# Rework of the FFN phase schedule: SP placed under code order, down-projection tail and finish carried into the next pass, and a PE broadcast for the last pass's layer-norm scale

A Trainium2 kernel in Tile, reviewed for correctness before it was run.

## The reference

~~~python
import jax, jax.numpy as jnp
from jax import lax
import numpy as np
D_MODEL = 1024
BATCH = 1
SEQ = 2048
DEPTH = 1
DEC_BATCH = 1
DEC_SEQ = 32
PAST_LEN = 512
CHUNK = 64
D_MIX = D_MODEL
W_GROUP = D_MIX // 4
POOL_WINDOWS = (2, 4, 8, 16)
N_POOL_GROUPS = len(POOL_WINDOWS)
POOL_GC = W_GROUP // N_POOL_GROUPS
POOL_HIST = max(POOL_WINDOWS) - 1
CONF_K = 31
SCONV_K = 3
MLP_CHUNK = 128
MLP_HEADS = 4
MLP_HD = W_GROUP // MLP_HEADS
D_IN = 8 * W_GROUP
D_FF = ((-(-8 * D_MODEL // 3) + 255) // 256) * 256
EPS = 1e-6
kernel_name = "hybrid_streaming_encoder_step"
def rms_norm(x, g):
    xf = x.astype(jnp.float32)
    y = xf * lax.rsqrt(jnp.mean(xf * xf, axis=-1, keepdims=True) + EPS)
    return (y * g.astype(jnp.float32)).astype(x.dtype)
def causal_depthwise(xh, w):
    return lax.conv_general_dilated(
        xh, w[:, None, :].astype(xh.dtype), (1,), 'VALID',
        dimension_numbers=('NWC', 'WIO', 'NWC'), feature_group_count=xh.shape[-1])
def pool_mixer(xh, start_pos, w_pool, scale):
    B, T, C = xh.shape
    L = T - POOL_HIST
    xf = xh.astype(jnp.float32)
    cs = jnp.concatenate([jnp.zeros((B, 1, C), jnp.float32), jnp.cumsum(xf, axis=1)], axis=1)
    pos = start_pos + jnp.arange(L)
    outs = []
    for g, w in enumerate(POOL_WINDOWS):
        sl = slice(g * POOL_GC, (g + 1) * POOL_GC)
        s = cs[:, POOL_HIST + 1:POOL_HIST + 1 + L, sl] - cs[:, POOL_HIST + 1 - w:POOL_HIST + 1 - w + L, sl]
        cnt = jnp.minimum(w, pos + 1).astype(jnp.float32)
        outs.append(s / cnt[None, :, None] - xf[:, POOL_HIST:, sl])
    p = jnp.stack(outs, axis=2)
    y = jnp.einsum('blgc,gcd->blgd', p, w_pool.astype(jnp.float32)).reshape(B, L, C)
    y = y * scale.astype(jnp.float32)
    return y.astype(xh.dtype), xh[:, -POOL_HIST:]
def conformer_conv(a, gate, hist, w_dw, b_dw, ln_g, ln_b):
    z = a * jax.nn.sigmoid(gate)
    zh = jnp.concatenate([hist.astype(z.dtype), z], axis=1)
    c = (causal_depthwise(zh, w_dw) + b_dw).astype(jnp.float32)
    mu = jnp.mean(c, axis=-1, keepdims=True)
    var = jnp.mean(jnp.square(c - mu), axis=-1, keepdims=True)
    n = (c - mu) * lax.rsqrt(var + EPS) * ln_g.astype(jnp.float32) + ln_b.astype(jnp.float32)
    return jax.nn.silu(n).astype(a.dtype), zh[:, -(CONF_K - 1):]
def short_conv(xs, bg, cg, hist, w):
    z = cg * xs
    zh = jnp.concatenate([hist.astype(z.dtype), z], axis=1)
    return bg * causal_depthwise(zh, w), zh[:, -(SCONV_K - 1):]
def chunk_mlp(u, v, w_s, b_s):
    B, L, C = v.shape
    Lc = min(L, MLP_CHUNK)
    n = L // Lc
    ws = w_s[:, :Lc, :Lc] * jnp.tril(jnp.ones((Lc, Lc), w_s.dtype))
    vr = v.reshape(B, n, Lc, MLP_HEADS, MLP_HD)
    mixed = jnp.einsum('hij,bnjhd->bnihd', ws, vr) + b_s[:, :Lc].T[None, None, :, :, None]
    return u * mixed.reshape(B, L, C).astype(u.dtype)
def run_trunk(x, start_pos, pool_h, conv_h, sc_h, g_mix, w_in, w_pool, pool_scale,
              w_conf_dw, b_conf_dw, conf_ln_g, conf_ln_b, w_sconv, w_s, b_s, w_out,
              g_ffn, w_gate, w_up, w_down, g_final):
    B = x.shape[0]
    new_pool, new_conv, new_sc, new_v = [], [], [], []
    for l in range(DEPTH):
        if pool_h is None:
            ph = jnp.zeros((B, POOL_HIST, W_GROUP), x.dtype)
            ch = jnp.zeros((B, CONF_K - 1, W_GROUP), x.dtype)
            sh = jnp.zeros((B, SCONV_K - 1, W_GROUP), x.dtype)
        else:
            ph, ch, sh = pool_h[l].astype(x.dtype), conv_h[l], sc_h[l]
        h = rms_norm(x, g_mix[l])
        p = jnp.einsum('bld,de->ble', h, w_in[l])
        seg = [p[..., i * W_GROUP:(i + 1) * W_GROUP] for i in range(8)]
        ya, ph_new = pool_mixer(jnp.concatenate([ph, seg[0]], axis=1), start_pos, w_pool[l], pool_scale[l])
        yb, ch_new = conformer_conv(seg[1], seg[2], ch, w_conf_dw[l], b_conf_dw[l], conf_ln_g[l], conf_ln_b[l])
        yc, sh_new = short_conv(seg[3], seg[4], seg[5], sh, w_sconv[l])
        yd = chunk_mlp(seg[6], seg[7], w_s[l], b_s[l])
        mix = jnp.concatenate([ya, yb, yc, yd], axis=-1)
        x = x + jnp.einsum('ble,ed->bld', mix, w_out[l])
        f = rms_norm(x, g_ffn[l])
        hid = jax.nn.silu(jnp.einsum('bld,df->blf', f, w_gate[l])) * jnp.einsum('bld,df->blf', f, w_up[l])
        x = x + jnp.einsum('blf,fd->bld', hid, w_down[l])
        new_pool.append(ph_new)
        new_conv.append(ch_new)
        new_sc.append(sh_new)
        new_v.append(seg[7])
    y = rms_norm(x, g_final)
    return y, jnp.stack(new_pool), jnp.stack(new_conv), jnp.stack(new_sc), jnp.stack(new_v)
def setup_inputs(seed: int = 0) -> dict:
    key = jax.random.key(seed)
    ks = jax.random.split(key, 24)
    nrm = lambda k, s, sc: jax.random.normal(k, s, jnp.float32) * sc
    return {
        "x_prompt": nrm(ks[0], (BATCH, SEQ, D_MODEL), 1.0),
        "x_sample": nrm(ks[1], (DEC_BATCH, DEC_SEQ, D_MODEL), 1.0),
        "state_pool": nrm(ks[2], (DEPTH, DEC_BATCH, POOL_HIST, W_GROUP), 1.0),
        "state_conv": nrm(ks[3], (DEPTH, DEC_BATCH, CONF_K - 1, W_GROUP), 0.5),
        "state_short_conv": nrm(ks[4], (DEPTH, DEC_BATCH, SCONV_K - 1, W_GROUP), 0.5),
        "g_mix": 1.0 + nrm(ks[5], (DEPTH, D_MODEL), 0.1),
        "w_in": nrm(ks[6], (DEPTH, D_MODEL, D_IN), D_MODEL ** -0.5),
        "w_pool": nrm(ks[7], (DEPTH, N_POOL_GROUPS, POOL_GC, POOL_GC), POOL_GC ** -0.5),
        "pool_scale": 1.0 + nrm(ks[8], (DEPTH, W_GROUP), 0.1),
        "w_conf_dw": nrm(ks[9], (DEPTH, CONF_K, W_GROUP), CONF_K ** -0.5),
        "b_conf_dw": nrm(ks[10], (DEPTH, W_GROUP), 0.02),
        "conf_ln_g": 1.0 + nrm(ks[11], (DEPTH, W_GROUP), 0.1),
        "conf_ln_b": nrm(ks[12], (DEPTH, W_GROUP), 0.02),
        "w_sconv": nrm(ks[13], (DEPTH, SCONV_K, W_GROUP), SCONV_K ** -0.5),
        "w_s": nrm(ks[14], (DEPTH, MLP_HEADS, MLP_CHUNK, MLP_CHUNK), MLP_CHUNK ** -0.5),
        "b_s": 1.0 + nrm(ks[15], (DEPTH, MLP_HEADS, MLP_CHUNK), 0.1),
        "w_out": nrm(ks[16], (DEPTH, D_MIX, D_MODEL), D_MIX ** -0.5),
        "g_ffn": 1.0 + nrm(ks[17], (DEPTH, D_MODEL), 0.1),
        "w_gate": nrm(ks[18], (DEPTH, D_MODEL, D_FF), D_MODEL ** -0.5),
        "w_up": nrm(ks[19], (DEPTH, D_MODEL, D_FF), D_MODEL ** -0.5),
        "w_down": nrm(ks[20], (DEPTH, D_FF, D_MODEL), D_FF ** -0.5),
        "g_final": 1.0 + nrm(ks[21], (D_MODEL,), 0.1),
    }
def reference(x_prompt, x_sample, state_pool, state_conv, state_short_conv, g_mix, w_in,
              w_pool, pool_scale, w_conf_dw, b_conf_dw, conf_ln_g, conf_ln_b, w_sconv,
              w_s, b_s, w_out, g_ffn, w_gate, w_up, w_down, g_final):
    assert x_sample.shape[1] <= CHUNK
    weights = (g_mix, w_in, w_pool, pool_scale, w_conf_dw, b_conf_dw, conf_ln_g, conf_ln_b,
               w_sconv, w_s, b_s, w_out, g_ffn, w_gate, w_up, w_down, g_final)
    y_prompt, pool_p, conv_p, sc_p, _ = run_trunk(x_prompt, 0, None, None, None, *weights)
    y_sample, pool_s, conv_s, sc_s, v_s = run_trunk(
        x_sample, PAST_LEN, state_pool, state_conv, state_short_conv, *weights)
    return (y_prompt, y_sample, pool_p, pool_s, conv_p, conv_s, sc_p, sc_s, v_s)
_drawn_inputs = setup_inputs
def setup_inputs(seed=0):
    import zlib
    import numpy as np
    out = dict(_drawn_inputs(seed))
    spreads = {}
    factors = {'b_conf_dw': 5.712, 'conf_ln_b': 8.0}
    for name, (base, spread) in spreads.items():
        noise = np.random.default_rng([zlib.crc32(name.encode()), seed]).standard_normal(out[name].shape)
        drawn = base * np.exp(spread * noise) if base else spread * noise
        out[name] = __import__('jax').numpy.asarray(drawn.astype(out[name].dtype))
    for name, factor in factors.items():
        out[name] = (out[name] * factor).astype(out[name].dtype)
    return out
~~~

## The kernel before

This version passed the check below.

Parts that the change does not touch are left out, as marked.

~~~python
from contextlib import ExitStack
import concourse.bass as bass
import concourse.tile as tile
from concourse import mybir
from concourse._compat import with_exitstack
F32 = mybir.dt.float32
F32R = mybir.dt.float32r
AF = mybir.ActivationFunctionType
ALU = mybir.AluOpType
P = 128
D = 1024
KT = D // P
T_PROMPT = 2048
T_SAMPLE = 32
T = T_PROMPT + T_SAMPLE
C = 416
NCH = T // C
TB = 104
NTB = C // TB
NIN = 16
DFF = 2816
NFB = DFF // P
EPS = 1e-6
FCH = (348, 348, 346, 346, 346, 346)
FO = tuple(sum(FCH[:i]) for i in range(len(FCH)))
FN = 348
FTB = 116
FNB = FN // FTB
FPASSES = ((0, 1), (2, 3), (4, 5))
NG = NFB // 2
H = KT // 2
ORDER = ("p1", "p5", "p7", "p6", "p2", "p3", "p4")
LEAD = 4
LAG = 3
MANUAL = {mybir.EngineType.DVE, mybir.EngineType.PE}
PASSES = ((0,), (1, 2), (3, 4))
HV = 96
WINDOWS = (2, 4, 8, 16)
OFF = {}
# ... lines 40 to 46 left out
NPAR = _o
# ... lines 48 to 65 left out
def trunk_kernel(ctx: ExitStack, tc: tile.TileContext, a):
    nc = tc.nc
    PSUM = bass.MemoryType.PSUM
    ctx.enter_context(tc.manual_schedule(engines=MANUAL))
    const = ctx.enter_context(tc.tile_pool(name="const", bufs=1))
    bigp = ctx.enter_context(tc.tile_pool(name="bigp", bufs=NCH))
    rowp = ctx.enter_context(tc.tile_pool(name="rowp", bufs=2))
    dramp = ctx.enter_context(tc.tile_pool(name="dramp", bufs=2, space=bass.MemoryType.DRAM))
    ps_mm = ctx.enter_context(tc.tile_pool(name="ps_mm", bufs=5, space=PSUM))
    ps_ax = ctx.enter_context(tc.tile_pool(name="ps_ax", bufs=3, space=PSUM))
    mixers = ExitStack()
    hlp = mixers.enter_context(tc.tile_pool(name="hlp", bufs=4))
    wts = mixers.enter_context(tc.tile_pool(name="wts", bufs=3))
    par = const.tile([P, NPAR], F32, name="par")
# ... lines 80 to 82 left out
    ident = const.tile([P, P], F32, name="ident")
# ... lines 84 to 88 left out
    ones = const.tile([P, P], F32, name="ones")
    nc.gpsimd.memset(ones, 1.0)
    mhalf = const.tile([P, NTB], F32, name="mhalf")
    nc.vector.memset(mhalf, -0.5)
    idle = ps_ax.tile([P, 512], F32, tag="ax", name="idle")
    for _ in range(8):
        nc.tensor.matmul(idle[:, :P], ones, ones, start=True, stop=True)
    warm = const.tile([P, NTB], F32, name="warm")
    nc.scalar.activation(out=warm, in_=mhalf, func=AF.Square)
    def row(name):
        return rowp.tile([P, C], F32, tag="row", name=name, bufs=6)
    def weight(pool, src, lo_eng, cuts=1, between=None, raw=None):
        hi = pool.tile([P, KT, P], F32R, tag="whi", name="whi")
        lo = pool.tile([P, KT, P], F32R, tag="wlo", name="wlo")
        hf, lf = (t.rearrange("p k m -> p (k m)") for t in (hi, lo))
        if raw is None:
            raw = wts.tile([P, D], F32, tag="raw", name="raw", bufs=2)
# ... lines 106 to 114 left out
    def sum_tok(ssum):
        tok = ps_ax.tile([P, 512], F32, tag="ax", name="tok")
# ... lines 117 to 121 left out
    def rsqrt_of(toks, scale, n=NTB, rt=None):
        ms = rowp.tile([P, NTB], F32, tag="ms", name="ms")
# ... lines 124 to 129 left out
        if rt is None:
            rt = rowp.tile([P, NTB], F32, tag="rt", name="rt", bufs=6)
        nc.gpsimd.tensor_tensor(out=rt[:TB, :n], in0=ms[:TB, :n], in1=mhalf[:TB, :n], op=ALU.pow)
        return rt
    def diagonal(rt, n=NTB):
        dg = row("dg")
        nc.vector.tensor_mul(
# ... lines 137 to 141 left out
    def spread(rt, n=NTB, dg=None):
        dg = diagonal(rt, n) if dg is None else dg
        rb = ps_ax.tile([P, 512], F32, tag="ax", name="rb")
        nc.tensor.matmul(rb[:, : n * TB], ones[:TB], dg[:TB, : n * TB], start=True, stop=True)
        return rb
    def spread_far(rt):
        line = dramp.tile([NTB, TB], F32, tag="line", name="line")
# ... lines 149 to 200 left out
    WAIT, LATE, DONE = object(), object(), object()
    debt = [0.0]
    def fill(budget):
        budget -= debt[0]
        late = []
# ... lines 206 to 216 left out
        while budget > 0 and spare:
            step = next(spare[0], DONE)
            if step is DONE:
                spare.pop(0)
            elif step is WAIT:
                break
            else:
                budget -= step
        for g in late:
            while (step := next(g, DONE)) is not WAIT:
                if step is DONE:
                    ahead.remove(g)
                    break
                budget -= step
        debt[0] = max(-budget, 0.0)
    made = {}
    def need(*names):
        for name in names:
            for _ in made[name]:
                pass
    def start(name, gen, spot=None):
        made[name] = gen
        ahead.insert(len(ahead) if spot is None else spot, gen)
    def behind(*names):
        while any(made[name].gi_frame for name in names):
            yield WAIT
    mh = {}
    def mixed_parts(c):
        hi = hlp.tile([P, KT, C], F32R, tag="hl", name="mhi")
        lo = hlp.tile([P, KT, C], F32R, tag="hl", name="mlo")
# ... lines 247 to 259 left out
        x2[c] = bigp.tile([P, KT, C], F32, tag="big", name="x2")
        nc.sync.dma_start(out=x2[c], in_=a["x"][c])
    x2d = dramp.tile([P, KT, T], F32, tag="x2d", name="x2d", bufs=1)
    rline = dramp.tile([NCH * NTB, TB], F32, tag="rline", name="rline", bufs=1)
    whole = set()
    def ffn_stats(c):
        acc = row("ssum")
        for ks in (range(6), range(6, KT)):
            while ks[0] and c not in whole:
                yield WAIT
            nc.sync.dma_start(
                out=x2d[:, ks[0] : ks[-1] + 1, c * C : (c + 1) * C], in_=x2[c][:, ks[0] : ks[-1] + 1]
            )
            for k in ks:
                sq = acc if k == 0 else row("sq")
                nc.scalar.activation(out=sq, in_=x2[c][:, k], func=AF.Square)
                if k:
# ... lines 277 to 283 left out
        yield WAIT
        nc.sync.dma_start(out=rline[c * NTB : (c + 1) * NTB].rearrange("j q -> q j"), in_=rt[:TB])
    def scales(r, t, n):
        nc.sync.dma_start(
            out=r[:, :n], in_=rline.rearrange("(o j) q -> o (j q)", o=1)[:, t : t + n].broadcast_to([P, n])
        )
    def w_out_pass(p, then=()):
        chunks = PASSES[p]
        order = (4, 5, 6, 7, 0, 1, 2, 3)
        for m0 in range(0, KT, 2):
            w = {m: ktiles(weight(wts, a["w_out"][m], nc.gpsimd)) for m in (m0, m0 + 1)}
            for c in chunks:
                need(("mixed", c))
                for m in w:
                    ps = ps_mm.tile([P, 512], F32, tag="mm", name="ps")
                    product(ps[:, :C], [w[m][k] for k in order], [mh[c][k] for k in order])
                    if (c, m) in then:
                        then[c, m]()
                    fill(3.7)
                    nc.vector.tensor_add(out=x2[c][:, m], in0=ps[:, :C], in1=x2[c][:, m])
            yield
    with ExitStack() as st:
        mconst = st.enter_context(tc.tile_pool(name="mconst", bufs=1, side="right"))
        segp = st.enter_context(tc.tile_pool(name="segp", bufs=1, side="right"))
        wpool = mconst.tile([P, 2, P], F32, name="wpool")
        wst = mconst.tile([P, 4, P], F32, name="wst")
        bsb = mconst.tile([P, 2, P], F32, name="bsb")
        def load_mixer_consts():
# ... lines 312 to 314 left out
            nc.gpsimd.affine_select(
                out=wst, in_=wst, compare_op=ALU.is_ge, fill=0.0, base=0,
                pattern=[[0, 4], [1, P]], channel_multiplier=-1,
            )
        rfirst = mconst.tile([P, C], F32, name="rfirst")
        def first_h():
            xr = bigp.tile([P, KT, C], F32, tag="big", name="xr")
            hi = hlp.tile([P, KT, C], F32R, tag="hl", name="hi")
            lo = hlp.tile([P, KT, C], F32R, tag="hl", name="lo")
            w = {}
            for m in (14, 15):
                w[m] = [wts.tile([P, KT, P], F32R, tag=t, name=t) for t in ("whi", "wlo")]
                w[m].append(wts.tile([P, D], F32, tag="raw", name="raw", bufs=2))
            def split(m, q, lo_eng):
# ... lines 329 to 334 left out
                )
            with tc.manual_schedule(engines={mybir.EngineType.Activation}):
                for q in range(KT // 2):
                    split(14, q, nc.gpsimd)
                    for o in ([slice(0, 1), slice(1, 2)] if q == 0 else [slice(2 * q, 2 * q + 2)]):
                        nc.sync.dma_start(out=xr[:, o], in_=a["x"][0, :, o])
                    for k in (2 * q, 2 * q + 1):
# ... lines 342 to 349 left out
        def rows_from_dram(c):
            def x(k):
                xk = segp.tile([P, C], F32, tag="x", name="xk", bufs=3)
# ... lines 353 to 357 left out
        def plain(out, ps, c):
            if c == 0:
                times_r(out, ps, c)
            else:
                nc.scalar.copy(out=out, in_=ps)
        prev = {}
        def halo(buf, name, h, p):
            n0, n1 = tail(p)
            if p == 0:
                nc.gpsimd.memset(buf[:, :, :h], 0.0)
            else:
                nc.gpsimd.tensor_copy(out=buf[:, :, :h], in_=prev[name])
            if n1 and name in a:
                nc.scalar.dma_start(out=buf[:, :, h + n0 : h + n0 + h], in_=a[name])
        def keep(buf, name, h, p):
            if p + 1 < len(PASSES):
                n0, _ = tail(p)
                prev[name] = segp.tile([P, 2, h], F32, tag="keep_" + name, name="keep")
# ... lines 376 to 385 left out
        def project(p, h, *ms, w=None, pre=(), then=()):
# ... lines 387 to 390 left out
            for c in PASSES[p]:
                if c:
                    need(("h", c))
                for m in ms:
                    if (c, m) in pre:
                        ps = pre[c, m]
                    else:
                        ps = ps_mm.tile([P, 512], F32, tag="mm", name="ps")
                        product(ps[:, :C], w[m], h[c])
                        if (c, m) in then:
                            then[c, m]()
                        fill(2.8 if p == 0 else 3.7)
                    yield c, m, ps[:, :C]
        def in_v(p, products):
            chunks = PASSES[p]
            n0, n1 = tail(p)
            v = segp.tile([P, 2, HV + width(p, 0)], F32, tag="seg", name="v", bufs=2)
# ... lines 408 to 415 left out
            for c in chunks:
                mix[c] = bigp.tile([P, KT, C], F32, tag="big", name="mix")
            start(("spatial", p), spatial(p, v))
        def in_short(p, h):
            need(("spatial", 2) if p == 2 else ("pooling", p - 1)) if p else None
            zs = segp.tile([P, 2, width(p, 2)], F32, tag="seg", name="zs", bufs=2)
            halo(zs, "short", 2, p)
# ... lines 423 to 456 left out
        def in_glu(p, h, **pre):
            if p > 1:
                need(*(("normed", c) for c in PASSES[p - 2]))
            if p:
                need(("taps", p - 1))
            z = segp.tile([P, 2, width(p, 30)], F32, tag="z", name="z")
            halo(z, "conv", 30, p)
            for t in range(2):
                for c, m, ps in project(p, h, 4 + t, 2 + t, **pre):
                    if m >= 4:
                        g = row("g")
                        if c == 0:
                            times_r(g, ps, c)
                            nc.scalar.activation(out=g, in_=g, func=AF.Sigmoid)
                            times_r(g, g, c)
                        else:
                            nc.scalar.activation(out=g, in_=ps, func=AF.Sigmoid)
                        continue
# ... lines 475 to 479 left out
            made["taps", p] = taps(p, z)
            spare.append(made["taps", p])
        def in_pool(p, h):
            need(("pooling", 1) if p == 2 else ("spatial", p))
            pz = segp.tile([P, 2, width(p, 15)], F32, tag="seg", name="pz", bufs=2)
            halo(pz, "pool", 15, p)
            for c, t, ps in project(p, h, 0, 1):
                for s, d, n in conv_pieces(p, 15, c):
                    if c == 0:
                        nc.vector.tensor_mul(
                            out=pz[:, t, s : s + n], in0=ps[:, d : d + n], in1=rfirst[:, d : d + n]
                        )
                    else:
                        nc.scalar.copy(out=pz[:, t, s : s + n], in_=ps[:, d : d + n])
            states(pz, "pool", 15, p)
            start(("pooling", p), pooling(p, pz))
        def in_gates(p, h, then=()):
            need(("short", p))
            for c, m, ps in project(p, h, 8, 9):
                o = mix[c][:, m - 4]
# ... lines 500 to 503 left out
        def spatial(p, v):
# ... lines 505 to 507 left out
            t0 = first // P * P
            while t0 < first + n0:
                i0, i1 = max(first - t0, 0), min(P, first + n0 - t0)
                todo.append((HV + t0 - first, i1, i0, t0 + i0 - first))
                t0 += P
            if n1:
                todo.append((HV + n0, n1, 0, n0))
            def turned(src, k, i0, dst):
                tp = ps_ax.tile([P, 512], F32, tag="ax", name="tp")
# ... lines 517 to 520 left out
                vt = segp.tile([P, 2 * P], F32, tag="vt", name="vt", bufs=2)
                nc.scalar.copy(out=vt[:k], in_=tp[:k, : 2 * P])
                return vt
            def mixed(vt, src, k, i0, dst):
                mx = ps_ax.tile([P, 2, 2, P], F32, tag="ax", name="mx")
# ... lines 526 to 532 left out
            def added(mx, src, k, i0, dst):
                n = k - i0
                done = 0
                while done < n:
                    c, o = PASSES[p][0] + (dst + done) // C, (dst + done) % C
                    m = min(n - done, C - o)
                    for j in range(2):
                        q = slice(64 * j, 64 * (j + 1))
# ... lines 541 to 550 left out
            vt = None
            for i in range(len(todo) + 1):
                mx = mixed(vt, *todo[i - 1]) if vt else None
                vt = turned(*todo[i]) if i < len(todo) else None
                yield LATE
                if mx:
# ... lines 557 to 559 left out
        def pooling(p, pz):
            late = None
            def multiply(c, t, cuts, lo, sa):
                ps = ps_ax.tile([P, 512], F32, tag="ax", name="pp")
# ... lines 564 to 568 left out
            for c in PASSES[p]:
# ... lines 570 to 572 left out
                for t in range(2):
                    x = pz[:, t, lo : lo + n]
                    sa = segp.tile([P, 30 + C], F32, tag="sum", name="sa", bufs=2)
                    sb = segp.tile([P, 30 + C], F32, tag="sumb", name="sb")
# ... lines 577 to 585 left out
                    fix = segp.tile([P, 15], F32, tag="fix", name="fix", bufs=2) if c == 0 else None
# ... lines 587 to 603 left out
        def taps(p, z):
            n = width(p, 30) - 30
            cost = 0.56 * n / C
            while p and any(made["normed", c].gi_frame for c in PASSES[p - 1]):
                yield WAIT
            cv = segp.tile([P, 2, 2 * C + 30], F32, tag="cv", name="cv")
# ... lines 610 to 623 left out
        def normed_silu(p, c, cv):
# ... lines 625 to 630 left out
            total = ps_ax.tile([P, 512], F32, tag="ax", name="total")
# ... lines 632 to 640 left out
            q0 = row("q0")
            q1 = row("q1")
            for t, q in enumerate((q0, q1)):
                for s, d, m in pcs:
                    nc.scalar.activation(out=q[:, d : d + m], in_=cv[:, t, s : s + m], func=AF.Square)
            nc.gpsimd.tensor_add(out=q0, in0=q0, in1=q1)
            yield WAIT
            yield WAIT
            tok = sum_tok(q0)
            yield LATE
            rt = rsqrt_of([tok], 1.0 / 256.0)
            yield WAIT
            rb = spread_far(rt)
            yield WAIT
            yield WAIT
            for t in range(2):
                for s, d, m in pcs:
                    nc.vector.tensor_mul(
                        out=cv[:, t, s : s + m], in0=rb[:, d : d + m], in1=cv[:, t, s : s + m]
                    )
                    nc.scalar.activation(
                        out=mix[c][:, 2 + t, d : d + m], in_=cv[:, t, s : s + m], func=AF.Silu,
                        bias=col("ln_b", t), scale=col("ln_g", t),
                    )
                yield 0.5
        h = {}
        rt = {}
        def stats(c):
            rt[c] = rowp.tile([P, NTB], F32, tag="rt", name="rt", bufs=6)
            for js in ((0, 1, 2), (3,)):
                xt = bigp.tile([P, KT * C], F32, tag="big", name="xt")
                for i, j in enumerate(js):
                    nc.sync.dma_start(out=xt[:TB, i * D : (i + 1) * D], in_=a["xt"][c, j])
                for i, j in enumerate(js):
                    xj = xt[:TB, i * D : (i + 1) * D]
                    nc.scalar.activation(out=xj, in_=xj, func=AF.Square, accum_out=rt[c][:TB, j : j + 1])
# ... lines 677 to 679 left out
        def normed(c):
            need(("stats", c))
            r = spread_far(rt[c])
            yield WAIT
            yield WAIT
            hi = hlp.tile([P, KT, C], F32R, tag="hl", name="hi")
            lo = hlp.tile([P, KT, C], F32R, tag="hl", name="lo")
# ... lines 687 to 689 left out
        raw = bigp.tile([P, KT * C], F32, tag="big", name="raw")
# ... lines 691 to 695 left out
        for ms in ((14, 15), (4,), (2,)):
            for m in ms:
                pre[0, m] = ps_mm.tile([P, 512], F32, tag="mm", name="ps")
            for k in range(KT):
                for m in ms:
                    product(
                        pre[0, m][:, :C], w[m][k : k + 1], h[0][k : k + 1], start=k == 0, stop=k == KT - 1
                    )
        dg = diagonal(rt[0])
        w[5] = ktiles(weight(wts, a["w_in"][5], nc.vector, 2))
        load_mixer_consts()
        rb = spread(rt[0], NTB, dg)
        nc.scalar.copy(out=rfirst, in_=rb[:, :C])
        in_v(0, project(0, h, 14, 15, w=w, pre=pre))
        start(("stats", 1), stats(1))
# ... lines 711 to 714 left out
        in_pool(0, h)
        in_gates(0, h, {(0, 12): lambda: start(("h", 2), normed(2), 0)})
        in_v(1, project(1, h, 14, 15))
        start(("stats", 3), stats(3))
# ... lines 719 to 721 left out
        in_glu(1, h)
        need(("pooling", 0), ("normed", 0), ("stats", 3), ("stats", 4))
        in_gates(1, h, {
            (1, 13): lambda: (start(("mixed", 0), mixed_parts(0), 0), start(("h", 3), normed(3), 0)),
        })
        for _ in w_out_pass(0, {(0, 5): lambda: start(("h", 4), normed(4), 0)}):
            pass
        in_v(2, project(2, h, 14, 15))
# ... lines 730 to 732 left out
        whole.add(0)
        start(("fstats", 0), ffn_stats(0))
        need(("pooling", 1), ("normed", 1), ("normed", 2))
        in_gates(2, h, {
            (3, 13): lambda: start(("mixed", 1), mixed_parts(1), 0),
            (4, 13): lambda: start(("mixed", 2), mixed_parts(2), 0),
        })
        for i, _ in enumerate(w_out_pass(1, {
            (1, 7): lambda: start(("mixed", 3), mixed_parts(3), 0),
            (2, 7): lambda: start(("mixed", 4), mixed_parts(4), 0),
        })):
            if i == 2:
                need(("taps", 2), ("normed", 3), ("normed", 4), ("pooling", 2))
    wgt = ctx.enter_context(tc.tile_pool(name="wgt", bufs=5, side="right", reuse_waits="tile"))
    td = {
        (p, name): dramp.tile([P, H * FN], F32, tag="td_%d_%s" % (p, name), name="td", bufs=1)
        for p in range(len(FPASSES)) for name in ORDER
        if p or name not in ("p1", "p5")
    }
    late = None
    def rows_in(t, p):
        n = FCH[FPASSES[p][0]]
        return t[:, : H * n].rearrange("p (k n) -> p k n", n=n)
    def sums_of(p):
        chunks = FPASSES[p]
        n = FCH[chunks[0]]
        yield from behind(*(
            ("fstats", c) for c in sorted({t // C for c in chunks for t in (FO[c], FO[c] + FCH[c] - 1)})
        ))
        r = []
        for c in chunks:
            r.append(late.tile([P, FN], F32, tag="rs", name="rs", bufs=2))
# ... lines 765 to 776 left out
        for kk in range(H):
# ... lines 778 to 806 left out
            yield 0.55
    f = [{} for _ in FPASSES]
    def place(p, name):
        pool, tag, bufs = {"p1": (wgt, "p1", 1), "p5": (wgt, "p5", 1)}.get(name, (bigp, "big", NCH))
        t = pool.tile([P, 2, H * FN], F32R, tag=tag, name="f_" + name, bufs=bufs)
# ... lines 812 to 814 left out
    def part(p, name):
        n = FCH[FPASSES[p][0]]
        hi, lo = place(p, name)
        nc.sync.dma_start(out=lo[:, : H * n].bitcast(F32), in_=td[p, name][:, : H * n])
# ... lines 819 to 823 left out
    def first_operands():
        n = FN
        yield from behind(("fstats", 0), ("fstats", 1))
        r = {}
        for c in (0, 1):
# ... lines 829 to 867 left out
    def weight_parts(src, tag="w", width=H, **bufs):
        hi = wgt.tile([P, width, P], F32R, tag=tag + "hi", name="whi", **bufs)
        lo = wgt.tile([P, width, P], F32R, tag=tag + "lo", name="wlo", **bufs)
# ... lines 871 to 874 left out
    def operands(src, g, first=False):
# ... lines 876 to 878 left out
        def raw():
            return late.tile([P, H * P], F32, tag="raw", name="raw", bufs=5)
        quads = ((0, 0), (1, 0), (1, 1), (0, 1))
        if first:
            pair = [wts.tile([P, D], F32, tag="raw", name="raw", bufs=2) for _ in range(2)]
            outs = [t[:, i * H * P : (i + 1) * H * P] for t in pair for i in range(2)]
        else:
            outs = [raw() for _ in quads]
        a11, a21, a22, a12 = (raw_of(*q, o) for q, o in zip(quads, outs))
        yield None
        s1 = wgt.tile([P, H * P], F32, tag="sum", name="sum", bufs=2)
        s3 = wgt.tile([P, H * P], F32, tag="sum", name="sum", bufs=2)
# ... lines 891 to 904 left out
    class Ahead:
        def __init__(self):
            self.blocks = [(src, g) for _ in FPASSES for g in range(NG) for src in ("w_gate", "w_up")]
            self.gens = {}
            self.done = {}
            self.made = 0
        def load(self, i):
            if i < len(self.blocks) and i not in self.gens:
                self.gens[i] = operands(*self.blocks[i], first=i == 0)
                next(self.gens[i])
        def upto(self, step):
            while self.made <= step and self.made < 7 * len(self.blocks):
                i = self.made // 7
                self.load(i)
                made = next(self.gens[i])
                self.done[self.made] = made if made else next(self.gens[i])
                self.made += 1
                if self.made % 7 == 4:
                    self.load(i + 1)
        def take(self, step):
            self.upto(step + LEAD)
            return self.done.pop(step)
    wq = Ahead()
    first_c, last_c = PASSES[1], PASSES[2]
    for c in first_c:
        whole.add(c)
        start(("fstats", c), ffn_stats(c))
    start(("first", 0), first_operands(), 1)
    stage = {}
    for i, _ in enumerate(w_out_pass(2, {
        (3, 6): lambda: start(("fstats", 3), ffn_stats(3)),
        (4, 6): lambda: (whole.add(3), start(("fstats", 4), ffn_stats(4))),
    })):
        if i == 1:
            need(("first", 0))
            for name in ("p7", "p6"):
                stage[name] = part(0, name)
                next(stage[name])
        if i == 2:
            wq.upto(2)
    whole.add(4)
    for name in ("p7", "p6"):
        for _ in stage[name]:
            pass
    mixers.close()
    ctx.enter_context(
        tc.manual_schedule(engines={mybir.EngineType.Pool, mybir.EngineType.Activation})
    )
    late = ctx.enter_context(tc.tile_pool(name="late", bufs=1, reuse_waits="tile"))
    def rowf(name):
        return late.tile([P, FN], F32, tag="rowf", name=name, bufs=8)
    def wide(w, x, n, ps, start, stop):
        whi, wlo = w
        xhi, xlo = x
        more = dict(skip_group_check=True)
        for k in range(H):
            nc.tensor.matmul(ps, whi[:, k], xhi[:, k, :n], start=start and k == 0, stop=False, **more)
            nc.tensor.matmul(ps, wlo[:, k], xhi[:, k, :n], start=False, stop=False, **more)
            nc.tensor.matmul(ps, whi[:, k], xlo[:, k, :n], start=False, stop=stop and k == H - 1, **more)
    xs = {}
    downs = []
    step = [0]
    due = [0.0]
    def down(c, m, w, hid):
        n = FCH[c]
        ps = ps_ax.tile([P, 512], F32, tag="ax", name="pd")[:, :n]
        for i, ((whi, wlo), (hhi, hlo)) in enumerate(zip(w, hid)):
            nc.tensor.matmul(ps, whi, hhi[:, :n], start=i == 0, stop=False)
            nc.tensor.matmul(ps, wlo, hhi[:, :n], start=False, stop=False)
            nc.tensor.matmul(ps, whi, hlo[:, :n], start=False, stop=i == 1)
        nc.vector.tensor_add(out=xs[c, m], in0=ps, in1=xs[c, m])
    def run_downs(k):
        for _ in range(min(k, len(downs))):
            downs.pop(0)[1]()
    def beside():
        due[0] += 16 / 14
        while due[0] >= 1 and downs and downs[0][0] <= step[0]:
            run_downs(1)
            due[0] -= 1
        due[0] = min(due[0], 2.0 if len(downs) > 12 else 1.0)
    budget = [1.0]
    def block(p, evac, after=lambda k: None):
        n = FCH[FPASSES[p][0]]
        bank = {}
        def form(name, b, fresh=True, less=0.0):
            if fresh:
                bank[b] = ps_mm.tile([P, 512], F32, tag="mm", name="pw")[:, :n]
            w = wq.take(step[0])
            wide(w, f[p][name], n, bank[b], fresh, True)
            fill(budget[0] - less)
        def then():
            beside()
            after(step[0] % 7)
            step[0] += 1
        form("p1", "a")
        r1 = rowf("r1")[:, :n]
        nc.scalar.copy(out=r1, in_=bank["a"])
        then()
        form("p5", "d")
        then()
        form("p7", "e")
        then()
        form("p6", "b", less=0.4)
        u2 = rowf("u2")[:, :n]
        nc.vector.tensor_add(out=u2, in0=bank["b"], in1=r1)
# ... lines 1010 to 1022 left out
    def ffn_pair(p, g, before, after):
        n = FCH[FPASSES[p][0]]
        sg, hid = {}, {}
        def gate(q, ps, plus):
# ... lines 1027 to 1031 left out
            sg[q] = s
        def up(q, ps, plus):
            s = sg[q]
            if plus is not None:
                nc.vector.tensor_add(out=plus if q != (0, 1) else s2[:, :n], in0=ps, in1=plus)
                ps = plus if q != (0, 1) else s2[:, :n]
            nc.vector.tensor_mul(out=s, in0=ps, in1=s)
            hi = late.tile([P, FN], F32R, tag="hid", name="hhi", bufs=16)
            lo = late.tile([P, FN], F32R, tag="hid", name="hlo", bufs=16)
            nc.scalar.copy(out=hi[:, :n], in_=s)
            nc.vector.tensor_sub(out=lo[:, :n], in0=s, in1=hi[:, :n].bitcast(F32))
            hid[q] = hi, lo
        block(p, gate, before)
        s2 = rowf("u4")
        block(p, up, after)
        return hid
    def quarters(g):
        for q in range(H):
            w = []
            for i in range(2):
                raw = late.tile([P, 2 * P], F32, tag="rawd", name="raw", bufs=4)
                nc.sync.dma_start(out=raw, in_=a["w_down"][2 * g + i, :, 2 * q * P : 2 * (q + 1) * P])
                hi = late.tile([P, 2, P], F32R, tag="dhi", name="dhi", bufs=6)
                lo = late.tile([P, 2, P], F32R, tag="dlo", name="dlo", bufs=6)
                hf, lf = (t.rearrange("p k m -> p (k m)") for t in (hi, lo))
                nc.scalar.copy(out=hf, in_=raw)
                nc.gpsimd.tensor_sub(out=lf, in0=raw, in1=hf.bitcast(F32))
                w.append((hi, lo))
            yield w
    def down_later(p, g, hid, lag):
        gen = quarters(g)
        w = {0: next(gen)}
        def one(m, i):
            q = m // 2
            if m % 2 == 0 and i == 0 and q + 1 < H:
                w[q + 1] = next(gen)
            down(FPASSES[p][i], m, [(hi[:, m % 2], lo[:, m % 2]) for hi, lo in w[q]], [hid[0, i], hid[1, i]])
        for m in range(KT):
            for i in range(2):
                downs.append((step[0] + lag, lambda m=m, i=i: one(m, i)))
    def halves(g):
        w = []
        for h in range(2):
            w.append([])
            for i in range(2):
                raw = late.tile([P, H * P], F32, tag="raw", name="raw", bufs=5)
                nc.sync.dma_start(out=raw, in_=a["w_down"][2 * g + i, :, h * H * P : (h + 1) * H * P])
                w[-1].append(weight_parts(raw))
        return w
    def token_scales(toks):
        ms = rowp.tile([P, NTB], F32, tag="ms", name="ms")
        w = FNB // len(toks)
        for j, tok in enumerate(toks):
            nc.vector.tensor_scalar(
                out=ms[:FTB, j * w : (j + 1) * w], in0=tok, scalar1=1.0 / D, scalar2=EPS,
                op0=ALU.mult, op1=ALU.add,
            )
        rt = rowp.tile([P, NTB], F32, tag="rt", name="rt", bufs=6)
# ... lines 1090 to 1105 left out
    def finish(c, reload=None):
        n = FCH[c]
        acc = row("ssum")[:, :FN]
        full(acc, n)
        for k in range(KT):
            sq = acc if k == 0 else row("sq")
            nc.scalar.activation(out=sq[:, :n], in_=xs[c, k], func=AF.Square)
            if k:
                nc.vector.tensor_add(out=acc[:, :n], in0=acc[:, :n], in1=sq[:, :n])
                yield 0.55
        yield WAIT
        yield WAIT
        tok = ps_ax.tile([P, 512], F32, tag="ax", name="tok")
        for j in range(FNB):
            sums(tok[:FTB, j : j + 1], acc, j)
        yield LATE
        rt = token_scales([tok[:FTB, :FNB]])
        yield WAIT
        dg = spread_diagonal(rt)
        yield WAIT
        rb = ps_ax.tile([P, 512], F32, tag="ax", name="rb")
        nc.tensor.matmul(rb[:, :FN], ones[:FTB], dg[:FTB, :FN], start=True, stop=True)
        r = row("rs")
        nc.scalar.copy(out=r[:, :n], in_=rb[:, :n])
        yield WAIT
        for k in range(KT):
# ... lines 1132 to 1137 left out
    def spread_diagonal(rt):
        dg = row("dg")
        nc.vector.tensor_mul(
            out=dg[:FTB, :FN].rearrange("p (j n) -> p j n", j=FNB),
            in0=ident[:FTB, :FTB].rearrange("p (j n) -> p j n", j=1).broadcast_to([FTB, FNB, FTB]),
            in1=rt[:FTB, :FNB].rearrange("p (j n) -> p j n", n=1).broadcast_to([FTB, FNB, FTB]),
        )
        return dg
    halfs = {}
    def residual(c, h):
        n = FCH[c]
        t = halfs[c, h] = late.tile([P, H * FN], F32, tag="xs", name="xs", bufs=4)
        v = t[:, : H * n].rearrange("p (k n) -> p k n", n=n)
        nc.sync.dma_start(out=v, in_=x2d[:, h * H : (h + 1) * H, FO[c] : FO[c] + n])
        for k in range(H):
            xs[c, h * H + k] = v[:, k]
    last = len(FPASSES) - 1
    pending = []
    def next_part(p, name):
        if name:
            g = part(p, name)
            next(g)
            pending.append((step[0], g))
        while pending and (pending[0][0] + 2 <= step[0] or not name):
            for _ in pending.pop(0)[1]:
                pass
            if not name:
                break
    def first_parts(k):
        if k == 0:
            next_part(0, "p2")
            while ("squares", 4) not in made:
                next(made["fstats", 4])
        elif k == 1:
            while ("squares", 3) not in made:
                next(made["fstats", 3])
            next_part(0, "p3")
        elif k == 2:
            next_part(0, "p4")
        elif k < 6:
            next_part(0, None)
        else:
            for c in FPASSES[0]:
                for h in range(2):
                    residual(c, h)
    active[0] = 2
    for p in range(len(FPASSES)):
        for g in range(NG):
            if g == 1 and p:
                need(*(("finish", c) for c in FPASSES[p - 1]))
            if g == 2 and p < last:
                start(("sums", p + 1), sums_of(p + 1))
            budget[0] = 1.6 if g == 0 else 1.0
            before = after = lambda k: None
            if p == 0 and g == 0:
                before = first_parts
            if p < last and g == NG - 1:
                need(("sums", p + 1))
                after = lambda k: next_part(p + 1, ORDER[k])
            hid = ffn_pair(p, g, before, after)
            if p == last and g == NG - 1:
                break
            down_later(p, g, hid, LAG if g else LAG + 7)
        if p < last:
            while downs:
                run_downs(1)
                if len(downs) % 4 == 0:
                    next_part(p + 1, None)
                fill(0.6)
            for i, c in enumerate(FPASSES[p]):
                start(("finish", c), finish(c, FPASSES[p + 1][i]), i)
    ca, cb = FPASSES[last]
    n = FCH[cb]
    while downs:
        run_downs(1)
    w = halves(NG - 1)
    def last_down(i, m):
        down(
            FPASSES[last][i], m, [(hi[:, m % H], lo[:, m % H]) for hi, lo in w[m // H]],
            [hid[0, i], hid[1, i]],
        )
    for m in range(KT):
        last_down(0, m)
    ahead.append(finish(ca))
    toks = [ps_mm.tile([P, 512], F32, tag="mm", name="tok")[:FTB, :1] for _ in range(FNB)]
    prev_sq = None
    for m in range(KT):
# ... lines 1225 to 1230 left out
        prev_sq = sq
        fill(1.2)
        if m in (1, 3, 5, 6, 7):
            for j in range(FNB):
                sums(toks[j], sq, j, m == 1, m == 7)
    rt = token_scales(toks)
    for _ in iter(lambda: fill(100.0) or bool(ahead), False):
        pass
    dg = spread_diagonal(rt)
    r = ps_ax.tile([P, 512], F32, tag="ax", name="rb")
    nc.tensor.matmul(r[:, :FN], ones[:FTB], dg[:FTB, :FN], start=True, stop=True)
    rs = rowf("rs")
    nc.scalar.copy(out=rs[:, :n], in_=r[:, :n])
    for k in range(KT):
        if k % H == H - 1:
# ... lines 1246 to 1249 left out
            out_rows(cb, k // H)
        else:
            scaled(cb, k, r)
OUTS = {
# ... lines 1254 to 1259 left out
def kernel(**inputs):
# ... lines 1261 to 1289 left out
    ins = {
        "x": x.reshape(NCH, C, KT, P).transpose(0, 3, 2, 1),
        "xt": x.reshape(NCH, NTB, TB, D),
        "par": par,
        "w_in": units(i["w_in"][0]),
# ... lines 1295 to 1307 left out
    for name, v in ins.items():
        v = np.ascontiguousarray(v)
        arrays["in_" + name] = v
        aps[name] = nc.dram_tensor("in_" + name, v.shape, F32, kind="ExternalInput").ap()
    for name, shape in OUTS.items():
        aps[name] = nc.dram_tensor("out_" + name, shape, F32, kind="ExternalOutput").ap()
# ... lines 1314 to 1331 left out
~~~

## The change

The change tightens the schedule around the three FFN passes. SP joins Pool and Activation in the manual schedule so that DMAs issue in code order. The drain loop between passes is removed: leftover down-projections and the start of `finish` ride in the `downs` queue beside the next pass's first pair of blocks, at a higher `pace`. The last mixer pass broadcasts its reciprocal root through a diagonal and a ones matmul instead of a DRAM round trip, and the first gate operands are prepared slightly later.

~~~diff
--- before.py
+++ after.py
@@ -649,10 +649,15 @@
             tok = sum_tok(q0)
             yield LATE
             rt = rsqrt_of([tok], 1.0 / 256.0)
             yield WAIT
-            rb = spread_far(rt)
-            yield WAIT
+            if p < 2:
+                rb = spread_far(rt)
+                yield WAIT
+            else:
+                dg = diagonal(rt)
+                yield WAIT
+                rb = spread(rt, NTB, dg)
             yield WAIT
             for t in range(2):
                 for s, d, m in pcs:
                     nc.vector.tensor_mul(
@@ -931,25 +936,25 @@
         start(("fstats", c), ffn_stats(c))
     start(("first", 0), first_operands(), 1)
     stage = {}
     for i, _ in enumerate(w_out_pass(2, {
-        (3, 6): lambda: start(("fstats", 3), ffn_stats(3)),
+        (3, 6): lambda: (start(("fstats", 3), ffn_stats(3)), wq.upto(2)),
         (4, 6): lambda: (whole.add(3), start(("fstats", 4), ffn_stats(4))),
     })):
         if i == 1:
             need(("first", 0))
             for name in ("p7", "p6"):
                 stage[name] = part(0, name)
                 next(stage[name])
-        if i == 2:
-            wq.upto(2)
     whole.add(4)
     for name in ("p7", "p6"):
         for _ in stage[name]:
             pass
     mixers.close()
     ctx.enter_context(
-        tc.manual_schedule(engines={mybir.EngineType.Pool, mybir.EngineType.Activation})
+        tc.manual_schedule(
+            engines={mybir.EngineType.Pool, mybir.EngineType.Activation, mybir.EngineType.SP}
+        )
     )
     late = ctx.enter_context(tc.tile_pool(name="late", bufs=1, reuse_waits="tile"))
     def rowf(name):
         return late.tile([P, FN], F32, tag="rowf", name=name, bufs=8)
@@ -976,23 +981,24 @@
     def run_downs(k):
         for _ in range(min(k, len(downs))):
             downs.pop(0)[1]()
     def beside():
-        due[0] += 16 / 14
+        due[0] += pace[0]
         while due[0] >= 1 and downs and downs[0][0] <= step[0]:
             run_downs(1)
             due[0] -= 1
-        due[0] = min(due[0], 2.0 if len(downs) > 12 else 1.0)
+        due[0] = min(due[0], 1.0)
     budget = [1.0]
+    pace = [16 / 14]
     def block(p, evac, after=lambda k: None):
         n = FCH[FPASSES[p][0]]
         bank = {}
         def form(name, b, fresh=True, less=0.0):
             if fresh:
                 bank[b] = ps_mm.tile([P, 512], F32, tag="mm", name="pw")[:, :n]
             w = wq.take(step[0])
             wide(w, f[p][name], n, bank[b], fresh, True)
-            fill(budget[0] - less)
+            fill(budget[0] - less * (budget[0] > 1))
         def then():
             beside()
             after(step[0] % 7)
             step[0] += 1
@@ -1040,9 +1046,11 @@
             lo = late.tile([P, FN], F32R, tag="hid", name="hlo", bufs=16)
             nc.scalar.copy(out=hi[:, :n], in_=s)
             nc.vector.tensor_sub(out=lo[:, :n], in0=s, in1=hi[:, :n].bitcast(F32))
             hid[q] = hi, lo
+        budget[0] = 1.2
         block(p, gate, before)
+        budget[0] = 0.6
         s2 = rowf("u4")
         block(p, up, after)
         return hid
     def quarters(g):
@@ -1114,8 +1122,9 @@
                 nc.vector.tensor_add(out=acc[:, :n], in0=acc[:, :n], in1=sq[:, :n])
                 yield 0.55
         yield WAIT
         yield WAIT
+        yield WAIT
         tok = ps_ax.tile([P, 512], F32, tag="ax", name="tok")
         for j in range(FNB):
             sums(tok[:FTB, j : j + 1], acc, j)
         yield LATE
@@ -1179,34 +1188,33 @@
         else:
             for c in FPASSES[0]:
                 for h in range(2):
                     residual(c, h)
+    def finish_of(p):
+        for i, c in enumerate(FPASSES[p]):
+            start(("finish", c), finish(c, FPASSES[p + 1][i]), i)
     active[0] = 2
     for p in range(len(FPASSES)):
         for g in range(NG):
-            if g == 1 and p:
-                need(*(("finish", c) for c in FPASSES[p - 1]))
             if g == 2 and p < last:
                 start(("sums", p + 1), sums_of(p + 1))
-            budget[0] = 1.6 if g == 0 else 1.0
+            pace[0] = 2 if p and g < 2 else 16 / 14
             before = after = lambda k: None
             if p == 0 and g == 0:
                 before = first_parts
+            elif g == 0:
+                before = lambda k: next_part(p, None) if pending else None
             if p < last and g == NG - 1:
                 need(("sums", p + 1))
                 after = lambda k: next_part(p + 1, ORDER[k])
             hid = ffn_pair(p, g, before, after)
             if p == last and g == NG - 1:
                 break
+            if g == 0 and p:
+                need(*(("finish", c) for c in FPASSES[p - 1]))
             down_later(p, g, hid, LAG if g else LAG + 7)
         if p < last:
-            while downs:
-                run_downs(1)
-                if len(downs) % 4 == 0:
-                    next_part(p + 1, None)
-                fill(0.6)
-            for i, c in enumerate(FPASSES[p]):
-                start(("finish", c), finish(c, FPASSES[p + 1][i]), i)
+            downs.append((step[0], lambda p=p: finish_of(p)))
     ca, cb = FPASSES[last]
     n = FCH[cb]
     while downs:
         run_downs(1)
~~~

## The check

The check is the build for the chip, then a run in the instruction-level simulator with its race detector on. The run must end, and the outputs must be finite and agree with the reference within bounds. The ways it can end:

A. it passes
B. a data race: two accesses to the same memory (SBUF, PSUM or DRAM) that nothing orders, a PSUM bank conflict among them
C. a semaphore race: a wait that different increments can meet, or an increment or clear that is not ordered with a wait and can change what the wait sees
D. deadlock or hang: instructions wait on each other for ever, whether the build finds the cycle, the simulator stops, or the run times out
E. NaN or inf turns up in an output or on the way
F. wrong values: finite, but they differ from the reference by more than the check allows
G. a read of memory that was never written or still holds another tile's data, or an access out of bounds
H. the build refuses the kernel: no space, an operand or instruction that the hardware rules do not allow, or a check of the builder such as low-precision accumulation
I. the chip stops the program with an error

## The review, before the run

**SP in code order against the `raw` slots (least trusted).** With SP in the manual set, a DMA that lacks its slot holds back every later SP DMA. The Trainium skill's "DMA: Bandwidth & Descriptors" says DMA engines do not wait on semaphores; the issuing sequencer does.

`operands` takes four tiles of `tag="raw"`, `bufs=5`, and issues all four loads before `yield None`. `Ahead.upto` calls `self.load(i + 1)` when `self.made % 7 == 4`, after p1, p5, p7 and p6 of block i. By the Winograd names, a11 and a21 are then dead. a12 is still needed for p2 and S4, and a22 for p4. Two held tiles leave three free slots for four loads, so the next block's a12 load waits for steps 4 and 5 of block i, which come later in code.

Block 2 with numbers:
- `take(13)` runs `upto(17)`, `made` becomes 18, and `load(3)` issues. Its fourth load has no slot.
- Step 13 ends the first `ffn_pair`, and `down_later(0, 0, ...)` runs `w = {0: next(gen)}`.
- `quarters` issues the `rawd` DMA on `nc.sync`, behind the stuck load. It then issues `nc.scalar.copy(out=hf, in_=raw)` and `nc.gpsimd.tensor_sub(out=lf, ...)`.
- `take(14)` makes step 18, `weight_parts(a12)` of block 2. Its Activation and Pool work sits behind those two instructions.

The cycle is: SP waits for block 2's a12, a12 waits for Activation and Pool, and they wait for a `rawd` DMA behind SP's stuck load. Before the change SP was free to issue `rawd` first. The bodies of `raw_of` and the rest of `operands` are not shown. However, ORDER puts p2 at index 4 and p4 at index 6, and the weight tags have five buffers for `LEAD = 4`, so preparing those weights early has no room. A load queue on Activation or Pool would already have blocked in the old version, so SP is the likely queue.

**Tail of `downs`.** Pass 0 starts consuming at step 24 with `due` at 1. By step 153 it has run floor(1 + 130·8/7) = 149 of 176. The remaining 27 plus the `finish_of` entry make 28. Pace 2 over steps 154 to 167 runs exactly 28, so `made["finish", c]` exists when `need` runs. There is no slack. Pass 1 leaves 23 or 24 plus one, which fits.

**Order of finish and residual.** `finish_of` is queued after the last down of its pass. `need(finish)` precedes `down_later` for g = 0, so `xs` of the new chunks is set before use. Safe.

**`pending` parts.** p3 and p4 remain after step 153. One is completed at step 154 and one at 155; they are used at 159 and 160. Safe.

**Layer-norm broadcast.** `diagonal` and `spread` give 4·104 = 416 columns, one PSUM bank, with `rb[:, j*TB+n] = rt[n, j]`. This matches the row it replaces. `tensor_mul` takes one PSUM and one SBUF input, which the skill's PSUM page allows. `rb` now holds one of three `ax` banks across yields. Two norms plus pooling reach three, so this is a smaller slot risk. The number of yields is unchanged.

**`wq.upto(2)` at (3, 6).** The two `wts` raw tiles are now taken after the raws of m = 6 and 7, whose readers come earlier in code. It still runs before `mixers.close()`. Safe.

**`first_parts`.** The squares of chunks 4 and 3 are driven before the p3 and p4 slots are needed, so SP order holds there.

**Numerics and races.** The arithmetic is the same apart from an exact-weight ones matmul. Tile still derives every wait, and no manual semaphore is added.

Chances: A 0.23, B 0.01, C 0.01, D 0.66, E 0.01, F 0.02, G 0.02, H 0.03, I 0.01.

Forecast: D

## The result

The version deadlocked.

~~~text
DeadlockException: Deadlock detected!
Tile raw_5516 (needed by I-5520, InstDMACopy from kernel.py::882) is waiting for a slot of tag 'raw' (without tag= or offset=, a tile's tag is its name) of pool 'late' (bufs=5); all of that tag's slots are held by raw_5350, raw_5351, raw_5513, raw_5514, raw_5515.
If the tiles on a line above must be live at the same time, raise bufs= for their tag or give some of them another tag.
  line 1322, in kernel: with tile.TileContext(nc, schedule_with_timeline_sim=True) as tc:
~~~

## The repair

A later version passed the same check. Against the failing version:

~~~diff
--- before.py
+++ after.py
@@ -881,21 +881,24 @@
         def raw_of(b, h, out):
             nc.sync.dma_start(out=out, in_=a[src][2 * g + b, :, h * H * P : (h + 1) * H * P])
             return out
         def raw():
             return late.tile([P, H * P], F32, tag="raw", name="raw", bufs=5)
         quads = ((0, 0), (1, 0), (1, 1), (0, 1))
         if first:
             pair = [wts.tile([P, D], F32, tag="raw", name="raw", bufs=2) for _ in range(2)]
             outs = [t[:, i * H * P : (i + 1) * H * P] for t in pair for i in range(2)]
+            a11, a21, a22, a12 = (raw_of(*q, o) for q, o in zip(quads, outs))
+            yield None
         else:
-            outs = [raw() for _ in quads]
-        a11, a21, a22, a12 = (raw_of(*q, o) for q, o in zip(quads, outs))
+            a11, a21 = (raw_of(*q, raw()) for q in quads[:2])
+            yield None
+            a22, a12 = (raw_of(*q, raw()) for q in quads[2:])
         yield None
         s1 = wgt.tile([P, H * P], F32, tag="sum", name="sum", bufs=2)
         s3 = wgt.tile([P, H * P], F32, tag="sum", name="sum", bufs=2)
         nc.vector.tensor_add(out=s1, in0=a21, in1=a22)
         yield weight_parts(a11)
         nc.vector.tensor_sub(out=s3, in0=a11, in1=a21)
         yield weight_parts(s1)
         yield weight_parts(s3)
         nc.vector.tensor_sub(out=s1, in0=s1, in1=a11)
@@ -908,29 +911,32 @@
         yield weight_parts(s1)
         yield weight_parts(a22)
     class Ahead:
         def __init__(self):
             self.blocks = [(src, g) for _ in FPASSES for g in range(NG) for src in ("w_gate", "w_up")]
             self.gens = {}
             self.done = {}
             self.made = 0
         def load(self, i):
-            if i < len(self.blocks) and i not in self.gens:
-                self.gens[i] = operands(*self.blocks[i], first=i == 0)
+            if i < len(self.blocks):
+                if i not in self.gens:
+                    self.gens[i] = operands(*self.blocks[i], first=i == 0)
                 next(self.gens[i])
         def upto(self, step):
             while self.made <= step and self.made < 7 * len(self.blocks):
                 i = self.made // 7
-                self.load(i)
+                if not self.made:
+                    self.load(0)
+                    self.load(0)
                 made = next(self.gens[i])
                 self.done[self.made] = made if made else next(self.gens[i])
                 self.made += 1
-                if self.made % 7 == 4:
+                if self.made % 7 in (4, 6):
                     self.load(i + 1)
         def take(self, step):
             self.upto(step + LEAD)
             return self.done.pop(step)
     wq = Ahead()
     first_c, last_c = PASSES[1], PASSES[2]
     for c in first_c:
         whole.add(c)
         start(("fstats", c), ffn_stats(c))
~~~

## Which parts matter

Each of these was run through the same check:

- only the part of the repair at lines 890 to 892 (from `else:`) of the failing version: passed the check
- only the part of the repair at lines 923 to 923 (from `self.load(i)`) of the failing version: deadlocked, as before
- only the part of the repair at lines 927 to 927 (from `if self.made % 7 == 4:`) of the failing version: deadlocked, as before

## Why

**The fault.** The change adds `mybir.EngineType.SP` to the manual schedule entered after `mixers.close()`, so SP's DMAs now go out in code order. The loads in `operands` were written for an SP that could let other DMAs pass. All four go out at once: `outs = [raw() for _ in quads]`, then `raw_of`, whose `nc.sync.dma_start` is line 882, the line in the message. They share `tag="raw"` with `bufs=5`.

**Slots.** `upto` calls `self.load(i + 1)` when `self.made % 7 == 4`, after four steps of block i. By then a11 and a21 of block i have had their last printed readers: the subtraction into `s3` (`in0=a11, in1=a21`) and the one into `s1` (`in0=s1, in1=a11`). a22 has not, because `yield weight_parts(a22)` is the block's last step, and a12's readers, in lines not printed, also come later, as the two older tiles in the message indicate. Two slots are held and three are free, but four are asked for.

The message has this shape. The list comprehension makes the tiles in one run, so raw_5513 to raw_5516 are the new a11, a21, a22 and a12. raw_5350 and raw_5351 fit the third and fourth tiles of the block before, a22 and a12.

**Code order.** With `LEAD = 4`, `made` reaches 7i + 4 in the take of step 7i − 1, so the waiting load stands there. Step 7i + 4, the next reader, is produced in the take of step 7i. The reads that free the held slots therefore come after the waiter in code.

For even i, a pair of blocks ends between those two takes, and `down_later` runs `w = {0: next(gen)}`. That puts a `rawd` DMA on SP behind the stuck load. It also puts `nc.scalar.copy(out=hf, in_=raw)` and a Pool subtraction in front of step 7i + 4's weight preparation.

The loop that closes is as follows:
- SP waits for a slot of block i.
- The slot waits for block i's weight preparation.
- Activation and Pool, in code order, wait for the `rawd` data.
- That DMA waits behind SP's stuck load.

By count the first such crossing is i = 2, where block 3 is loaded. Block 0 uses `wts`, so the earlier load of block 1 does not meet this shortage. The load of block 2 (i = 1) does meet it, but `down_later` does not run between its two takes. In the version before, SP was outside the manual set, so the `rawd` DMA could pass the waiting load, and that version passed.

**The repair.** The part at lines 890 to 892 passes alone. It loads only a11 and a21 at `made % 7 == 4`: two held plus two asked for is four of five. a22 and a12 are loaded at the next resume of the generator. With the old `Ahead`, that happens when step 7(i + 1) is made, after all readers of block i stand earlier in code. The old `made if made else next(...)` absorbs the extra `yield None`. None of the loads in `operands` then waits on a reader later in code, so this is a cure.

The parts at 923 and 927 each deadlock alone. In those runs `operands` still issues all four loads before its first `yield None`, and with the old `load` a second call for a block already in `self.gens` does nothing, so the four loads stay together. In the whole repair they, with the new `load` body (not run alone), bring the second pair forward to `made % 7 == 6`. There only the old a22 is still held: one plus two plus two fills the five slots. That gains lead time and is not the cure.

The `finish_of`, `pace`, layer-norm and `fill` edits are untouched by the repair, so they do not by themselves make the check fail.

**Not settled.** The message names tiles of one tag and no engine cycle. The body of `weight_parts` is left out, so its engines are inferred. Which block owns raw_5516 is not shown. Removing SP from the manual set, or `bufs=6`, might also pass; neither was run.

## On a chip

No program reaches the chip, because the deadlock over slots is found at the build. If that order were put into the queues it should hang there too, since it is an unsatisfiable set of waits of the kind the Trainium skill's "Debugging Trainium Hangs" lists first; this is inferred from the order in the code and was not run.

## The review in hindsight

The review forecast D and named the tag, the count and the waiter. The deciding step was "Two held tiles leave three free slots for four loads", joined to the fact that SP now issues in code order. The tool's list of two older and three new tiles, with the fourth new one waiting, is that sum.

It also placed the waiter in code: `take(13)` runs `upto(17)`, so `load(3)` comes before the `rawd` DMA of `down_later`, and step 18 comes after both. It argued that the loads sit on SP because Activation and Pool were already in code order in a version that passed; line 882 bears this out with `nc.sync.dma_start`.

What remains open is the exact block. The review worked block 2 as its example, and the message does not say which block's tiles are held. The places it called safe, such as `finish_of`, `pending` and `wq.upto(2)`, are unchanged in the variant that passed.

## What to carry to other kernels

When an engine is added to a manual schedule, go through every slot wait on that engine's queue and check that the reads which free the slot stand earlier in the code. A prefetch that asks for more slots than are free did no harm here while the queue could be reordered; in code order it holds back every later DMA on that queue until a slot comes free. Count slots at the point where the load is issued: compare tiles still to be read by later code plus tiles asked for with `bufs`. Splitting the prefetch, so that each half is issued when enough slots are free, was enough here.
